# A change to a kernel

A Trainium2 kernel in raw Bass. Each change is traced through the code before it is run; then its result is given, and at the end why.

## The inputs

From the reference program:

~~~python
D_MODEL = 1024
BATCH = 1
SEQ = 256
DEPTH = 2
POOL_WINDOWS = (2, 4, 8, 16)
POOL_GROUP = 128
POOL_WIDTH = POOL_GROUP * len(POOL_WINDOWS)
ATTN_HEADS = 8
HEAD_DIM = 64
ATTN_WIDTH = ATTN_HEADS * HEAD_DIM
MOBA_BLOCK = 256
MOBA_TOPK = 3
Q_CHUNK = 64
RNN_BLOCKS = 10
RNN_BLOCK = 128
RNN_WIDTH = RNN_BLOCKS * RNN_BLOCK
RNN_CONV = 4
RG_C = 8.0
D_FF = 2816
FFN_CONV = 3
EPS = 1e-6
NEG_INF = -1e30
N_EVEN = (DEPTH + 1) // 2
N_ODD = DEPTH // 2
DEPTH_2 = 1
N_BRANCH = 4
D_MIX = D_MODEL // N_BRANCH
HEAD_A = 64
H_A = D_MIX // HEAD_A
LORA_W = 32
LORA_A = 32
LORA_V = 32
LORA_G = 64
LNX_EPS = 64e-5
CHUNK = 128
GROUP_B = 64
G_B = D_MIX // GROUP_B
CONV_K = 3
GROUP_D = 16
G_D = D_MIX // GROUP_D
N_STATE = 64
D_FF_2 = 4 * D_MODEL
LN_EPS = 1e-5
A_COLS = 3 * D_MIX + LORA_W + LORA_A + LORA_G
B_COLS = 2 * D_MIX
C_COLS = 3 * D_MIX
D_COLS = D_MIX
GATE_COLS = N_BRANCH * D_MODEL
OFF_B = A_COLS
OFF_C = OFF_B + B_COLS
OFF_D = OFF_C + C_COLS
OFF_G = OFF_D + D_COLS
def setup_inputs(seed=0):
    out = dict(first_inputs(seed))
    for name, value in second_inputs(seed + 1).items():
        if name != "x":
            out[name + "_2"] = value
    return out
def setup_inputs(seed=0):
    import zlib
    import numpy as np
    out = dict(_drawn_inputs(seed))
    spreads = {}
    factors = {'pa_q_gain': 5.107,
     'pa_k_gain': 5.546,
     'rg_conv_b': 2.992,
     'rg_b_a': 64.0,
     'rg_b_x': 47.717,
     'ffn_conv_b': 5.204,
     'rwkv_w2_2': 8.0,
     'rwkv_a0_2': 8.0,
     'rwkv_a2_2': 4.32,
     'rwkv_kk_2': 26.56,
     'rwkv_ka_2': 6.289,
     'rwkv_rk_2': 3.112,
     'rwkv_lnx_w_2': 8.0,
     'rwkv_lnx_b_2': 64.0,
     'sg_ln_w_2': 8.0,
     'sg_ln_b_2': 64.0,
     'sg_bs_2': 7.443,
     's5_a_re_2': 64.0,
     's5_a_im_2': 64.0,
     's5_b_re_2': 64.0,
     's5_b_im_2': 64.0,
     's5_c_re_2': 64.0,
     's5_c_im_2': 64.0,
     's5_log_dt_2': 64.0}
    for name, (base, spread) in spreads.items():
        noise = np.random.default_rng([zlib.crc32(name.encode()), seed]).standard_normal(out[name].shape)
        drawn = base * np.exp(spread * noise) if base else spread * noise
        out[name] = __import__('jax').numpy.asarray(drawn.astype(out[name].dtype))
    for name, factor in factors.items():
        out[name] = (out[name] * factor).astype(out[name].dtype)
    return out
~~~

## The kernel

This version passes the check below. Parts that the changes do not touch are left out, as marked.

~~~python
from contextlib import ExitStack
import concourse.bass as bass
import numpy as np
from concourse import mybir
F32 = mybir.dt.float32
F32R = mybir.dt.float32r
ALU = mybir.AluOpType
ACT = mybir.ActivationFunctionType
AX = mybir.AxisListType.X
MUL, ADD, SUB, MAX, MIN = ALU.mult, ALU.add, ALU.subtract, ALU.max, ALU.min
T = 256
TWO_PI = 6.283185307179586
ROUND = 12582912.0
VECS = [
    ("norm_mix0", 8), ("norm_mix1", 8), ("norm_ffn0", 8), ("norm_ffn1", 8), ("pool_scale", 4),
    ("q_gain", 1), ("k_gain", 1), ("rg_cw", 40), ("rg_cb", 10), ("rg_ba", 10), ("rg_bx", 10),
# ... lines 17 to 61 left out
    st = np.zeros((128, 4, 8))
    for j in range(4):
        st[:, j] = (2 * j + i // 64)[:, None] == np.arange(8)[None, :]
    c["cmask"] = st.reshape(128, 32)
    return [np.concatenate([np.asarray(c[n], np.float32) for n, _ in names], 1) for names in (CONSTS, CONSTS2)]
def split8(nk):
# ... lines 68 to 74 stand in the diff
    [("ffn_w_in0", 0), ("ffn_w_in0", 22), ("ffn_w_in0", 1)],
    [("rg_w_in", 10), ("rg_w_in", 11), ("rg_w_in", 12)],
    [("ffn_w_in1", 0), ("ffn_w_in1", 22), ("ffn_w_in1", 1)],
# ... lines 78 to 84 stand in the diff
    3, ("V",), ("S", 6), ("P", 5), ("T", 4), 2, ("O", 0), ("S", 7), ("P", 6), ("T", 5), ("A",), 1, ("O", 1), ("P", 7), ("T", 6),
    ("A",), 0, ("T", 7), ("O", 2), ("G", 3), ("A",), ("G", 2), ("A",), ("O", 3), ("G", 1), ("A",), ("G", 0), ("A",),
]
def weight_order():
    o = []
    def whole(w, nk, ms):
        for m in ms:
# ... lines 92 to 106 left out
    for l in range(2):
# ... lines 108 to 113 left out
        if l == 0:
            for n in range(2):
                for m in range(10):
                    whole("rg_w_in", 8, (m + 10 - 10 * n,))
                    if m in ADA_RG[n]:
# ... lines 119 to 143 left out
class Signal:
# ... lines 145 to 148 left out
    def up(self, key, by=1):
        self.n += by
        self.at[key] = self.n
        return self.sem, by
    def alias(self, key):
        self.at[key] = self.n
    def wait_ge(self, e, key=None):
        if not Signal.dry:
            v, k = self.n if key is None else self.at[key], (id(e), id(self))
            if Signal.passed.get(k, 0) < v:
                Signal.passed[k] = v
                e.wait_ge(self.sem, v)
class Blank:
    def then_inc(self, *_):
        return self
# ... lines 164 to 167 left out
def build(nc, d, out):
    with ExitStack() as ctx:
        cnt = [0]
        def alloc(stack, name, shape, dt=F32):
            cnt[0] += 1
            return stack.enter_context(nc.sbuf_tensor(f"{name}_{cnt[0]}", shape, dt))
        def signal(name):
            return Signal(ctx.enter_context(nc.semaphore("s_" + name)))
        ps = [ctx.enter_context(nc.psum_tensor(f"ps{i}", [128, 512], F32)) for i in range(8)]
# ... lines 177 to 198 left out
        cf = alloc(ctx, "cf", [128, 8, 10])
# ... lines 200 to 231 left out
        gate = alloc(st, "gate", [128, 10, T])
        xr = alloc(st, "xr", [128, 10, T])
        rr = alloc(st, "rr", [128, 10, T])
        ii = alloc(st, "ii", [128, 10, T])
        yh = alloc(st, "yh", [128, 10, T], F32R)
        yl = alloc(st, "yl", [128, 10, T], F32R)
        wab = alloc(st, "wab", [128, 20, 128])
        xl = alloc(st, "xl", [128, 3, T])
        sc = alloc(st, "sc", [128, 4, T])
# ... lines 241 to 304 left out
        def P(name, i=0, n=1):
            return vec[:, VOFF[name] + i:VOFF[name] + i + n]
# ... lines 307 to 310 left out
        cfr = [cf[:, n, :] for n in range(8)]
# ... lines 312 to 326 left out
        gslot, turns, before, held = {}, 0, {}, [None] * 3
# ... lines 328 to 340 left out
        high, low, through = signal("high"), signal("low"), signal("through")
        square, sum_v, sum_g, stat = signal("square"), signal("sum_dve"), signal("sum_pool"), signal("stat")
        mean, root, scaled, hhigh, hlow = (signal(n) for n in ("mean", "root", "scaled", "hhigh", "hlow"))
# ... lines 344 to 348 left out
        rg_pe, rg_act, rg_dve, rg_pool = signal("rg_pe"), signal("rg_act"), signal("rg_dve"), signal("rg_pool")
# ... lines 350 to 355 left out
        where = {}
# ... lines 357 to 369 left out
        def tensor_program(e):
# ... lines 371 to 373 left out
            def mm(o, l, r, start=True, stop=True):
                return e.matmul(o, l, r, start=start, stop=stop)
            def take(key):
                while spin[0] % 8 in held:
                    spin[0] += 1
                b = spin[0] % 8
                spin[0] += 1
                if b in freed:
                    s, ev = freed.pop(b)
                    s.wait_ge(e, ev)
                held.add(b)
                where[key] = b
                return ps[b]
            def give(key, s, ev):
                b = where[key]
                held.discard(b)
                freed[b] = s, ev
# ... lines 391 to 405 left out
            def project(w, ms, n):
                linear(w, ms, lambda k: (hh[:, k, 0:T], hl[:, k, 0:T]), 8, lambda k: hlow.wait_ge(e, (n, "scaled", k)))
# ... lines 408 to 425 left out
            def stats(n):
# ... lines 427 to 429 left out
                square.wait_ge(e, (n, 7))
# ... lines 431 to 458 left out
            def mod_turn():
                r, ada["late"] = ada["late"], None
                if r is not None:
                    p = take(("mod", r))
                    ada_act.wait_ge(e, r)
                    for q in range(4):
                        t = e.transpose(p[:, q * 128:q * 128 + 128], mrow[:, q * 128:q * 128 + 128], ident)
                    t.then_inc(*ada_pe.up(r))
                    give(("mod", r), ada_dve, ("mod", r))
            def pool_attn():
# ... lines 469 to 478 left out
                def row_stats():
# ... lines 480 to 482 left out
                    square.wait_ge(e, (0, 7))
# ... lines 484 to 502 left out
                def spread(g):
                    p = take(("b", g))
# ... lines 505 to 510 left out
                def values():
                    for z in range(2):
                        p = take(("vt", z))
# ... lines 514 to 518 left out
                def pool_out(g):
                    p = take(("po", g))
# ... lines 521 to 524 left out
                def scores(hd):
                    j, r = hd // 2, 64 * (hd % 2)
                    p = take(("s", hd))
# ... lines 528 to 533 left out
                def turn_p(hd):
                    p = take(("t", hd))
# ... lines 536 to 540 left out
                def values_of(j):
                    p = take(("o", j))
# ... lines 543 to 557 left out
                def also(m):
                    if m == 2:
                        mod_turn()
                residual(1, "pa_w_out", 8, pair(pah, pal), lambda k: at_dve.wait_ge(e, ("pal", k)), also, (4, 5, 6, 3, 2, 7, 1, 0))
            def conv_ffn(l):
# ... lines 563 to 569 left out
                give((w, 2), ff_dve, (l, "u", 2))
                for m in range(2, 22):
                    if m > 2:
                        project(w, [m], n)
                        give((w, m), ff_dve, (l, "u", m))
                    project(w, [m + 22], n)
# ... lines 576 to 593 stand in the diff
                for m in range(3, 10):
                    if m == 3:
                        project("rg_w_in", [13, 14], 2)
                    elif m > 4:
                        project("rg_w_in", [m + 10], 2)
                    give(("rg_w_in", m + 10), rg_dve, ("x", m))
                    for i in RI[m]:
                        ri(i)
                    if m in ADA_RG[0]:
# ... lines 603 to 610 stand in the diff
                        ri(i)
                outs = [take(("rg_w_out", m)) for m in range(8)]
                at = [(k, m) for k in range(8) for m in range(8)] + [(k, m) for m in range(8) for k in (8, 9)]
                for k, m in at:
                    c = number["rg_w_out", 0, k]
                    j = turn[c] % NS
                    low.wait_ge(e, c)
                    rg_dve.wait_ge(e, ("yl", k))
                    o, a, z = outs[m][:, 0:T], whi[j][:, m, :], wlo[c % NR][:, m, :]
                    mm(o, a, yh[:, k, :], k == 0, False)
                    mm(o, a, yl[:, k, :], False, False)
                    t = mm(o, z, yh[:, k, :], False, k == 9)
                    if k == 9:
                        t.then_inc(*rg_pe.up(("out", m)))
# ... lines 625 to 627 left out
            def y_of(m, n):
                c = number["yw", m, YW[n][0]]
                p = take(("yw", m, n))
# ... lines 631 to 637 left out
            def mixers():
# ... lines 639 to 653 left out
                def merge(m, n):
                    c = 19 + 8 * n + m
                    project("w_in", [c], 4)
                    give(("w_in", c), mx_act, ("gate", m, n))
                    if n:
                        y_of(m, n)
                def sg():
                    p = take("sg_mean")
# ... lines 662 to 667 left out
                    p = take("sg_var")
# ... lines 669 to 674 left out
                    p = take("sg_turn")
# ... lines 676 to 682 left out
                    for j in range(2):
                        p = take(("sg_mix", j))
# ... lines 685 to 892 left out
        def scalar_program(e):
            split = [0]
            ada = [0]
            def act(o, i, func, scale=1.0, bias=0.0, acc=None):
                return e.activation(o, i, func, bias=bias, scale=scale, accum_out=acc)
# ... lines 898 to 911 left out
            def out_of(w, m, nk=8):
                through.wait_ge(e, tail(w, m, nk))
                return ps[where[w, m]][:, 0:T]
# ... lines 915 to 930 left out
            def high_of_h(n, m):
                last_h = {1: ("pa_w_in", 0), 2: ("ffn_w_in0", 43), 3: ("rg_w_in", 9), 4: ("ffn_w_in1", 43), 5: ("w_in", 26)}
                if n and m == 0:
                    through.wait_ge(e, tail(*last_h[n]))
                    if n > 3:
                        ada_dve.wait_ge(e, "gsc")
                        sh = mod[:, 24 * (n - 4):24 * (n - 4) + 8].unsqueeze(2).to_broadcast([128, 8, 2])
                        act(hh[:, :, T:T + 2], sh, ACT.Copy).then_inc(*hhigh.up((n, "shift")))
                act(hh[:, m, 0:T], x[:, m, :], ACT.Copy, gain(n, m)).then_inc(*hhigh.up((n, m)))
            def h_tiles(n):
                stats(n)
                for k in range(8):
# ... lines 943 to 951 left out
                    act(hh[:, k, 0:T], r, ACT.Copy).then_inc(*hhigh.up((n, "scaled", k)))
# ... lines 953 to 964 left out
            def mod_step():
# ... lines 966 to 970 left out
                if k == 7:
# ... lines 972 to 974 left out
                    act(mrow[:, :], ps[where["ada", r]][:, :], ACT.Copy).then_inc(*ada_act.up(r))
            def s5_params():
                dt, mag, ph = cpar[0], cpar[2], cpar[3]
                act(dt, P("s_ldt", 0, 8), ACT.Exp).then_inc(*par_act.up("dt"))
                par_dve.wait_ge(e, "mag")
                act(mag, mag, ACT.Exp).then_inc(*par_act.up("mag"))
# ... lines 981 to 999 left out
            def pool_attn():
# ... lines 1001 to 1003 left out
                def column(c):
                    feed(tail("pa_w_in", c))
                    if 3 < c < 12:
# ... lines 1007 to 1009 left out
                        act(sq[:, a, :], out_of("pa_w_in", c), ACT.Square).then_inc(*at_act.up(("sq", c)))
                        at_dve.wait_ge(e, "gq")
                        act(qk[:, c - 4, :], out_of("pa_w_in", c), ACT.Copy, gq[:, :] if c < 8 else P("k_gain")).then_inc(*at_act.up(("qk", c - 4)))
                    elif c > 11:
                        act(vf[:, c - 12, :], out_of("pa_w_in", c), ACT.Copy).then_inc(*at_act.up(("v", c - 12)))
                    if c == 8:
                        stats(0)
                        at_dve.wait_ge(e, "var")
                        act(tk[:, 1, :], tk[:, 0, :], ACT.Sqrt).then_inc(*at_act.up("root"))
                def sums(g):
                    at_dve.wait_ge(e, ("hm", g))
                    act(iv[:, g, :], iv[:, g, :], ACT.Sqrt).then_inc(*at_act.up(("hr", g)))
                    if g == 0:
                        act(cpar[15], P("c", 0, 8), ACT.Sigmoid).then_inc(*ada_act.up("sig"))
                def spread(g):
# ... lines 1025 to 1027 left out
                    for z in range(2):
                        i = iv[:, g, z * 8:z * 8 + 8].rearrange("p (j s) -> p j s", j=2)[:, :, 2:4].unsqueeze(3).to_broadcast([128, 2, 2, 64])
                        t = act(ivk[:, z, :, :].rearrange("p j (s d) -> p j s d", s=2), i, ACT.Copy)
                    t.then_inc(*at_act.up(("ivk", g)))
                def values():
                    for z in range(2):
                        at_dve.wait_ge(e, "tk")
                        at_pe.wait_ge(e, ("vt", z))
                        act(vt[:, z, :], ps[where["vt", z]][:, :], ACT.Copy, tk[:, 1, 2 * z:2 * z + 1]).then_inc(*at_act.up(("vt", z)))
                def scores(hd):
                    s = sm[:, hd, :]
                    at_dve.wait_ge(e, ("max", hd))
                    act(L[:, hd, 0:128], L[:, hd, 0:128], ACT.Exp, bias=s[:, 0:1], acc=s[:, 2:3])
                    act(L[:, hd, 128:384], L[:, hd, 128:384], ACT.Exp, bias=s[:, 1:2], acc=s[:, 3:4]).then_inc(*at_act.up(("exp", hd)))
                def turn_p(hd):
                    at_pe.wait_ge(e, ("t", hd))
                    act(PT[:, hd, :], ps[where["t", hd]][:, 0:384], ACT.Copy).then_inc(*at_act.up(("PT", hd)))
                def pool_out(g):
                    at_pe.wait_ge(e, ("po", g))
                    act(pah[:, g, :], ps[where["po", g]][:, 0:T], ACT.Copy, P("pool_scale", g)).then_inc(*at_act.up(("pah", g)))
                def values_of(j):
                    at_pe.wait_ge(e, ("o", j))
                    act(pah[:, 4 + j, :], ps[where["o", j]][:, 0:T], ACT.Copy).then_inc(*at_act.up(("pah", 4 + j)))
# ... lines 1051 to 1057 left out
            def conv_ffn(l):
# ... lines 1059 to 1066 left out
                def behind(m):
                    if m >= 2:
                        k = m - 2
                        ff_dve.wait_ge(e, (l, "mul", k))
                        act(hidh[l][:, k, :], zg_[:, k % 3, :], ACT.Copy).then_inc(*ff_act.up((l, "hi", k)))
                    if 1 <= m <= 22:
# ... lines 1073 to 1075 left out
                        act(z, z, ACT.Gelu_apprx_tanh).then_inc(*ff_act.up((l, "gelu", k)))
                for m in range(22):
# ... lines 1078 to 1080 left out
                    else:
                        feed(tail(w, m))
                        last_tap(zu_, "u", m, out_of(w, m), m)
# ... lines 1084 to 1086 left out
                    else:
                        feed(tail(w, m + 22))
                        last_tap(zg_, "g", m + 22, out_of(w, m + 22), m)
# ... lines 1090 to 1094 left out
                def also(m):
                    next(steps, None)
                    if l == 0 and m == 3:
                        rg_dve.wait_ge(e, "c1")
                        act(cfr[1], cfr[1], ACT.Exp).then_inc(*rg_act.up("c1"))
                residual(2 * l + 2, f"ffn_w_out{l}", 22, also)
            def rglru():
                stat.wait_ge(e, 2)
                e.dma_start(wab[:, :, :], d["rg_wab"]).then_inc(*wab_in.up("all", 16))
                h_tiles(2)
                def last_tap(m):
                    if m < 3:
                        rg_dve.wait_ge(e, ("lift", m))
# ... lines 1108 to 1140 stand in the diff
                    for i in RI[m]:
# ... lines 1142 to 1162 stand in the diff
                            gather(3, m)
                            high_of_h(3, m)
                    feed(number["rg_w_out", 0, k])
                feed(first(3))
            def mixers():
# ... lines 1168 to 1174 left out
                def column(m):
                    feed(tail("w_in", m))
                    if m < 7:
                        o = lo_[:, :] if m == 6 else (fr, fk, fv)[m // 2][:, m % 2, :]
                        rw_dve.wait_ge(e, ("lift", m) if m in lifted else "omu")
                        act(o, lifted[m] if m in lifted else out_of("w_in", m), ACT.Copy, omu[:, m:m + 1]).then_inc(*rw_act.up(("mix", m)))
                    elif m < 11:
                        act((gu, gv)[(m - 7) // 2][:, (m - 7) % 2, :], out_of("w_in", m), ACT.Gelu_apprx_tanh).then_inc(*sg_act.up(("in", m - 7)))
                    elif m < 15:
                        act((cb, cc_)[(m - 11) // 2][:, (m - 11) % 2, :], out_of("w_in", m), ACT.Copy).then_inc(*sv_act.up(("in", m - 11)))
# ... lines 1185 to 1188 left out
                    else:
                        act(yd[:, m - 17, :], out_of("w_in", m), ACT.Copy).then_inc(*s5_act.up(("u", m - 17)))
                def merge(m, n):
                    c = 19 + 8 * n + m
                    feed(tail("w_in", c))
                    if n == 0:
                        s5_dve.wait_ge(e, ("turned back", m))
                        act(ga[:, m, :], out_of("w_in", c), ACT.Sigmoid).then_inc(*mx_act.up(("gate", m, 0)))
# ... lines 1197 to 1201 left out
                    act(gt[i], out_of("w_in", c), ACT.Sigmoid).then_inc(*mx_act.up(("gate", m, n)))
                    c = number["yw", m, YW[n][0]]
                    feed(c)
                    if n == 3:
# ... lines 1206 to 1208 left out
                        act(gt[j], ps[where["yw", m, n]][:, T:2 * T], ACT.Sigmoid).then_inc(*mx_act.up(("glu", m)))
                def gather_branches(m):
                    feed(number["yw", m, 0])
                    mx_dve.wait_ge(e, ("merged", m))
                    act(mgh[:, m, :], ga[:, m, :], ACT.Copy).then_inc(*mx_act.up(("mh", m)))
                def sg():
                    yield
                    sg_dve.wait_ge(e, "var")
                    act(me[:, 0, :], me[:, 0, :], ACT.Sqrt).then_inc(*sg_act.up("root"))
                    yield
                    sg_pe.wait_ge(e, "turn")
                    act(gvT[:, :, :], ps[where["sg_turn"]][:, :].rearrange("p (z c) -> p z c", z=2), ACT.Copy).then_inc(*sg_act.up("turn"))
                    yield
                    yield
                def s5():
                    for _ in range(9):
                        yield
                    for hf in range(2):
                        s5_dve.wait_ge(e, ("y", hf))
                        act(yd[:, hf, :], yd[:, hf, :], ACT.Gelu_apprx_tanh).then_inc(*s5_act.up("y"))
                    yield
                def rwkv():
                    rw_dve.wait_ge(e, ("shift", 6))
                    act(lo_[0:32, :], lo_[0:32, :], ACT.Tanh).then_inc(*rw_act.up("tanh"))
                    act(lo_[64:128, :], lo_[64:128, :], ACT.Sigmoid).then_inc(*rw_act.up("lg_in"))
                    yield
                    rw_pe.wait_ge(e, "lora")
                    for j in range(2):
                        o = slice(j * T, j * T + T)
                        act(ld[:, j, :], ps[where["lw"]][:, o], ACT.Sigmoid, bias=P("w0", j)).then_inc(*rw_act.up(("lw", j)))
                        act(aa[:, j, :], ps[where["la"]][:, o], ACT.Sigmoid, bias=P("a0", j)).then_inc(*rw_act.up(("la", j)))
                    rw_act.alias("lw")
                    rw_act.alias("la")
                    act(fg, ps[where["lg"]][:, 0:512].rearrange("p (j t) -> p j t", j=2), ACT.Copy).then_inc(*rw_act.up("lg"))
                    yield
                    rw_dve.wait_ge(e, "en")
                    act(en[:, :], en[:, :], ACT.Exp).then_inc(*rw_act.up("en"))
                    act(Rt[:, :, :], cs[:, :, :], ACT.Exp).then_inc(*rw_act.up("rt"))
                    rw_dve.wait_ge(e, "ld")
                    rw_act.wait_ge(e, "rt")
                    act(cs[:, :, :], cs[:, :, :], ACT.Exp, -1.0).then_inc(*rw_act.up("cs"))
                    act(ld, ld, ACT.Exp).then_inc(*rw_act.up("ld"))
# ... lines 1251 to 1253 left out
                    act(fe, ps[where["kk"]][:, 0:512].rearrange("p (j t) -> p j t", j=2), ACT.Sqrt).then_inc(*rw_act.up("kk"))
# ... lines 1255 to 1257 left out
                    for nm, dst in (("b", BT), ("k", KT), ("v", VT)):
                        rw_pe.wait_ge(e, ("T", nm))
                        act(dst[:, :, :], ps[where["T", nm]][:, 0:512].rearrange("p (z c) -> p z c", z=2), ACT.Copy).then_inc(*rw_act.up(("T", nm)))
# ... lines 1261 to 1263 left out
                    for lv in range(1, 6):
                        for z in range(2):
                            rw_pe.wait_ge(e, ("Q", lv, z))
                            act(Q[:, z, :, :], ps[where["Q", lv, z]][:, :].rearrange("p (h t) -> p h t", h=4), ACT.Copy).then_inc(*rw_act.up(("Q", lv, z)))
                        yield
                        yield
                    for z in range(2):
                        rw_pe.wait_ge(e, ("U0", z))
                        act(U0[:, z, :], ps[where["U0", z]][:, 0:256], ACT.Copy).then_inc(*rw_act.up(("U0", z)))
                    yield
                    for c in range(4):
# ... lines 1275 to 1278 left out
                        act(SA[rows, z, :], ps[where["SA", c]][rows, 0:256], ACT.Copy).then_inc(*rw_act.up(("SA", c)))
# ... lines 1280 to 1282 left out
                    for j in range(2):
                        rw_pe.wait_ge(e, ("o", j))
                        act(o_[:, j, :], ps[where["wkv", j]][:, 0:T], ACT.Copy).then_inc(*rw_act.up(("o", j)))
# ... lines 1286 to 1288 left out
                    act(fe, fe, ACT.Sqrt).then_inc(*rw_act.up("ln_root"))
# ... lines 1290 to 1302 left out
            def relu_ffn():
                stat.wait_ge(e, 5)
                h_tiles(5)
                def high_of(m):
                    ff_act.wait_ge(e, (2, "sq", m))
                    act(hid2h[:, m, :], zz[:, m % 4, :], ACT.Copy).then_inc(*ff_act.up((2, "hi", m)))
                for m in range(32):
                    feed(tail("ffn_w1", m))
                    r = zz[:, m % 4, :]
                    if m < 3:
                        ff_dve.wait_ge(e, (2, "lift", m))
                        act(r, r, ACT.Relu, bias=shw[:, m:m + 1]).then_inc(*ff_act.up((2, "relu", m)))
                    else:
                        if m > 3:
                            ff_dve.wait_ge(e, (2, "lo", m - 4))
                        act(r, out_of("ffn_w1", m), ACT.Relu).then_inc(*ff_act.up((2, "relu", m)))
# ... lines 1319 to 1326 left out
            act(dmy[:, :], dmy[:, :], ACT.Sqrt).then_inc(*at_act.up("dummy"))
# ... lines 1328 to 1352 left out
        def vector_program(e):
            split = [0]
            ada = {"n": 0, "late": None}
            def tt(o, a, b, op):
                return e.tensor_tensor(o, a, b, op)
            def ts(o, a, s1, s2, op0, op1=None):
                return e.tensor_scalar(o, a, s1, None, op0) if s2 is None else e.tensor_scalar(o, a, s1, s2, op0, op1)
            def stt(o, a, s, b, op0, op1):
                return e.scalar_tensor_tensor(out=o, in0=a, scalar=s, in1=b, op0=op0, op1=op1)
            def low_of(lo, src, hi):
                return tt(lo, src, hi.bitcast(F32), SUB)
# ... lines 1364 to 1375 left out
            def out_of(w, m, nk=8):
                through.wait_ge(e, tail(w, m, nk))
                return ps[where[w, m]][:, 0:T]
# ... lines 1379 to 1440 left out
            def mod_turn():
                r, ada["late"] = ada["late"], None
                if r is not None:
                    o = mod[:, 16 * r:16 * r + 16].rearrange("p (g q) -> p g q", q=4)
                    a_ = P("ada_b", 16 * r, 16).rearrange("p (g q) -> p g q", q=4)
                    ada_pe.wait_ge(e, r)
                    i_ = ps[where["mod", r]][:, :].rearrange("p (q g s) -> p g q s", g=4, s=32)[:, :, :, 0]
                    tt(o, i_, a_, ADD).then_inc(*ada_dve.up(("mod", r)))
# ... lines 1449 to 1453 left out
            def s5_params():
# ... lines 1455 to 1469 left out
                for v in (c1, c2, TWO_PI - c1 - c2):
                    par_dve.wait_ge(e)
                    stt(c[6], c[7], -v, c[6], MUL, ADD).then_inc(*par_dve.up(("off", v)))
# ... lines 1473 to 1515 left out
                for n in range(8):
# ... lines 1517 to 1524 left out
                    stt(a, C("iota"), c[14][:, n:n + 1], a, MUL, ADD).then_inc(*par_dve.up(("a", n)))
# ... lines 1526 to 1533 left out
            def pool_attn():
                ts(gq[:, :], P("q_gain"), 0.125, None, MUL).then_inc(*at_dve.up("gq"))
                def column(c):
                    feed(tail("pa_w_in", c))
                    if c < 4:
                        mean.wait_ge(e, ("rst", 0))
                        tt(u[:, c, 16:], out_of("pa_w_in", c), rst[:, :], MUL).then_inc(*at_dve.up(("u", c)))
                    if c == 8:
                        row_stats()
                def row_stats():
# ... lines 1544 to 1549 left out
                    root.wait_ge(e, 0)
                    e.reciprocal(rst[:, :], rst[:, :]).then_inc(*mean.up(("rst", 0)))
                    at_act.wait_ge(e, "root")
# ... lines 1553 to 1572 left out
                def scores(hd):
# ... lines 1574 to 1578 left out
                    stt(L[:, hd, 0:128], p[:, 0:128], iv[:, g, a:a + 1], dms[hd][:, 0:128], MUL, ADD)
                    stt(L[:, hd, 128:384], p[:, 128:384], iv[:, g, 8 + a:9 + a], dms[hd][:, 128:384], MUL, ADD).then_inc(*at_dve.up(("L", hd)))
# ... lines 1581 to 1590 left out
                def pool_out(g):
                    at_act.wait_ge(e, ("pah", g))
                    stt(pal[:, g, :], ps[where["po", g]][:, 0:T], P("pool_scale", g), pah[:, g, :].bitcast(F32), MUL, SUB).then_inc(*at_dve.up(("pal", g)))
                def values_of(j):
                    at_act.wait_ge(e, ("pah", 4 + j))
                    low_of(pal[:, 4 + j, :], ps[where["o", j]][:, 0:T], pah[:, 4 + j, :]).then_inc(*at_dve.up(("pal", 4 + j)))
# ... lines 1597 to 1602 left out
                def also(m):
                    next(steps, None)
                    if m == 2:
                        mod_turn()
                residual(1, "pa_w_out", 8, also)
            def decay():
                c = cfr
# ... lines 1610 to 1615 left out
                rg_act.wait_ge(e, "c1")
# ... lines 1617 to 1626 left out
                    rg_dve.wait_ge(e)
                    tt(c[3], c[3], c[2], MUL).then_inc(*rg_dve.up("c3"))
                    rg_dve.wait_ge(e)
                    ts(c[3], c[3], 1.0 / n, None, ADD).then_inc(*rg_dve.up("c3"))
                rg_dve.wait_ge(e)
                tt(c[3], c[3], c[1], MUL).then_inc(*rg_dve.up("c3"))
# ... lines 1633 to 1640 stand in the diff
            def conv_ffn(l):
                w = f"ffn_w_in{l}"
                zu_, zg_ = zu[l], zg[l]
                stat.wait_ge(e, 2 * l + 1)
                h_tiles(2 * l + 1)
                for i in range(3):
                    lift(zl[l][:, i, :], 2 * l + 1, i).then_inc(*ff_dve.up((l, "lift", i)))
                def taps(z, nm, m, src, slot):
                    ff_act.wait_ge(e, (l, nm, slot))
                    stt(z[:, slot % 3, 1:], src[:, 0:T - 1], P(f"ffn_cw{l}", 44 + m), z[:, slot % 3, 1:], MUL, ADD).then_inc(*ff_dve.up((l, nm, "mid", slot)))
                    ff_dve.wait_ge(e)
                    stt(z[:, slot % 3, 2:], src[:, 0:T - 2], P(f"ffn_cw{l}", m), z[:, slot % 3, 2:], MUL, ADD).then_inc(*ff_dve.up((l, nm, slot)))
                def behind(m):
                    if m >= 2:
                        k = m - 2
                        ff_act.wait_ge(e, (l, "hi", k))
                        low_of(hidl[l][:, k, :], zg_[:, k % 3, :], hidh[l][:, k, :]).then_inc(*ff_dve.up((l, "lo", k)))
                    if 1 <= m <= 22:
                        k = m - 1
                        z = zg_[:, k % 3, :]
                        ff_act.wait_ge(e, (l, "gelu", k))
                        tt(z, z, zu_[:, k % 3, :], MUL).then_inc(*ff_dve.up((l, "mul", k)))
                for m in range(22):
                    if m > 1:
                        feed(tail(w, m))
                    taps(zu_, "u", m, out_of(w, m) if m > 1 else zl[l][:, 2 * m, :], m)
                    if m:
                        feed(tail(w, m + 22))
                    taps(zg_, "g", m + 22, out_of(w, m + 22) if m else zl[l][:, 1, :], m)
# ... lines 1670 to 1675 stand in the diff
                    next(steps, None)
                    mod_turn()
                    if l == 0 and m in (2, 4):
                        next(decays)
                    if l == 1 and m == 0:
                        for n, nm in enumerate(("norm_mix2", "norm_ffn2")):
                            ada_dve.wait_ge(e)
                            stt(gsc[:, n, :], mod[:, 24 * n + 8:24 * n + 16], 1.0, P(nm, 0, 8), ADD, MUL).then_inc(*ada_dve.up("gsc"))
                residual(2 * l + 2, f"ffn_w_out{l}", 22, also)
            def rglru():
                stat.wait_ge(e, 2)
                def taps(m):
                    src = xl[:, m, :] if m < 3 else out_of("rg_w_in", m + 10)
                    rg_act.wait_ge(e, ("x", m))
                    for s in (1, 2, 3):
# ... lines 1691 to 1714 stand in the diff
                for m in range(3):
                    taps(m)
# ... lines 1717 to 1743 stand in the diff
                            add_to_x(3, m, ps[where["rg_w_out", m]][:, 0:T])
                            if m:
                                low_of_h(3, m - 1)
                        low_of_h(3, 7)
                    feed(number["rg_w_out", 0, k])
                feed(first(3))
            def mixers():
# ... lines 1751 to 1760 left out
                def column(m):
                    feed(tail("w_in", m))
                    if m < 7:
                        o = lo_[:, :] if m == 6 else (fr, fk, fv)[m // 2][:, m % 2, :]
                        p = lifted[m] if m in lifted else out_of("w_in", m)
                        rw_dve.wait_ge(e)
                        rw_act.wait_ge(e, ("mix", m))
                        stt(o[:, 1:], p[:, 0:T - 1], P("mu", m), o[:, 1:], MUL, ADD).then_inc(*rw_dve.up(("shift", m)))
                    elif 14 < m < 17:
                        j = m - 15
                        p = out_of("w_in", m)
# ... lines 1772 to 1775 left out
                        for s in (1, 2):
                            stt(y[:, s:], ci[:, 0:T - s], P("cw", (2 - s) * 2 + j), y[:, s:], MUL, ADD).then_inc(*sv_dve.up(("tap", j, s)))
                            sv_dve.wait_ge(e)
                        tt(y, y, cb[:, j, :], MUL).then_inc(*sv_dve.up("y"))
                def merge(m, n):
# ... lines 1781 to 1791 left out
                    mx_act.wait_ge(e, ("gate", m, n))
                    p = ps[where["yw", m, n]][:, 0:T]
                    if n == FIRST:
                        tt(pm[:, m, :], p, g, MUL).then_inc(*mx_dve.up(("prod", m, n)))
                        mx_dve.alias(("sum", m, n))
# ... lines 1797 to 1800 left out
                def gather_branches(m):
# ... lines 1802 to 1805 left out
                    mx_act.wait_ge(e, ("gate", m, 0))
# ... lines 1807 to 1809 left out
                    for k in {0: (), 7: (6, 7)}.get(m, (m - 1,)):
                        mx_act.wait_ge(e, ("mh", k))
                        low_of(mgl[:, k, :], ga[:, k, :], mgh[:, k, :]).then_inc(*mx_dve.up(("ml", k)))
                def sg():
# ... lines 1814 to 1824 left out
                    sg_act.wait_ge(e, "root")
                    e.reciprocal(me[:, 0, :], me[:, 0, :]).then_inc(*sg_dve.up("inv"))
                    sg_dve.wait_ge(e)
                    for j in range(2):
                        stt(gv[:, j, :], gv[:, j, :], P("sglw", j), me[:, 0, :], MUL, MUL).then_inc(*sg_dve.up(("norm", j)))
# ... lines 1830 to 1842 left out
                def s5():
# ... lines 1844 to 1861 left out
                    stt(cc[:, 1, :, :], cc[:, 1, :, :], -1.0, cd[:, 0, :, :], MUL, SUB).then_inc(*s5_dve.up("c"))
# ... lines 1863 to 1873 left out
                    for i in range(8):
# ... lines 1875 to 1895 left out
                        if i == 4:
                            s5_pe.wait_ge(e, ("y", 3))
                            stt(yd[:, 0, :], yd[:, 0, :], P("s_d", 0), ps[where["s5y", 0]][:, 0:T], MUL, ADD).then_inc(*s5_dve.up(("y", 0)))
                        yield
                    s5_pe.wait_ge(e, ("y", 7))
                    stt(yd[:, 1, :], yd[:, 1, :], P("s_d", 1), ps[where["s5y", 1]][:, 0:T], MUL, ADD).then_inc(*s5_dve.up(("y", 1)))
                    yield
                def rwkv():
# ... lines 1904 to 1916 left out
                    c4 = cs[:, :, :].rearrange("p j (c t) -> p (j c) t", t=64)
# ... lines 1918 to 2099 left out
                e.tensor_tensor(ii[:, m, :], ii[:, m, :], xr[:, m, :], MUL).then_inc(*rg_pool.up(("ix", m)))
# ... lines 2101 to 2153 left out
def lay(i):
# ... lines 2155 to 2180 left out
    o["rg_w_in"] = tiles(a["rg_w_in"][0])
# ... lines 2182 to 2196 left out
    sc = np.stack([a["s5_c_re_2"][0], a["s5_c_im_2"][0]]).reshape(2, 8, 2, 16, 64)
# ... lines 2198 to 2213 left out
~~~

## The check

Each version is built for the chip and then run in the instruction-level simulator with its race detector on. The run must end, and the outputs must be finite and agree with the reference within bounds. A version can fail by a data race, a semaphore race, a deadlock, NaN or inf, wrong values, a read of memory that it has not written, or a refusal by the build. The simulator fills memory that was never written with NaN and refuses most reads of bytes that still belong to an earlier tile. The race detector takes semaphore waits and drains, with what follows from them, as order. Queue order serves between TensorE's matmuls and transposes, except in the row-tile case below; on another engine it does not order a compute instruction's write after an earlier compute instruction's read, whatever the distance. It also counts as data races, when nothing orders them, two engines on one PSUM bank and 32-partition quadrant, reads included; two matmuls from different row tiles of one tiling mode into one bank and quadrant; and two Pool instructions in which different Q7 cores both read or both write the same 16 partitions, the cores being counted from each operand's start partition. A wait on an engine's compute instruction covers its earlier compute instructions. Most reads of SBUF or PSUM bytes last written under another tensor's name are refused, padding included.

## Change 1, to the kernel above

~~~diff
--- before.py
+++ after.py
@@ -68,7 +68,7 @@
     n = -(-nk // 8)
     return [nk // n + (i < nk % n) for i in range(n)]
 ADA_IN = ((), (2, 5, 8, 11, 14, 17, 19, 21))
-ADA_RG = ((5, 7, 9), (1, 3, 5, 7, 8))
+ADA_RG = ((5, 7, 9), (1, 3, 5, 7, 9))
 YW = ((0, 2), (2, 2), (4, 2), (6, 4))
 EARLY = [
     [("pa_w_in", 4)],
@@ -78,7 +78,8 @@
     [("w_in", 6), ("w_in", 2), ("w_in", 3)],
     [("ffn_w1", 0), ("ffn_w1", 1), ("ffn_w1", 2)],
 ]
-RI = ((), (), (), (), (), (), (0, 1), (2, 3), (4, 5), (6,), (7,), (8,), (9,)) + ((),) * 7
+RI = ((), (), (), (), (), (0, 1), (2,), (3, 4), (5,), (6, 7), (8, 9)) + ((),) * 9
+FOURS = ((0, 4), (4, 8), (8, 10))
 ATTN = [
     4, 8, 5, 9, 6, ("N", 0), 10, ("B", 0), 7, ("S", 0), 11, ("S", 1), ("P", 0), 12, ("N", 1), ("S", 2), ("P", 1), ("T", 0),
     13, ("B", 1), ("S", 3), ("P", 2), ("T", 1), ("A",), 14, ("S", 4), ("P", 3), ("T", 2), 15, ("S", 5), ("P", 4), ("T", 3), ("A",),
@@ -576,18 +577,19 @@
                     give((w, m + 22), ff_dve, (l, "g", m))
                     if m in ADA_IN[l]:
                         mod_step()
+                    if m == 4:
+                        mod_turn()
                 def also(m):
                     mod_turn()
                 residual(2 * l + 2, f"ffn_w_out{l}", 22, pair(hidh[l], hidl[l]), lambda k: ff_dve.wait_ge(e, (l, "lo", k)), also)
             def rglru():
                 def ri(m):
-                    p, p2 = take(("r", m)), take(("i", m))
+                    p = take(("ri", m))
                     wab_in.wait_ge(e, "all")
                     rg_dve.wait_ge(e, ("x", m))
                     mm(p[:, 0:T], wab[:, m, :], xr[:, m, :]).then_inc(*rg_pe.up(("r", m)))
-                    mm(p2[:, 0:T], wab[:, 10 + m, :], xr[:, m, :]).then_inc(*rg_pe.up(("i", m)))
-                    give(("r", m), rg_act, ("r", m))
-                    give(("i", m), rg_act, ("i", m))
+                    mm(p[:, T:2 * T], wab[:, 10 + m, :], xr[:, m, :]).then_inc(*rg_pe.up(("i", m)))
+                    give(("ri", m), rg_act, ("i", m))
                 early(2)
                 for m in range(3):
                     give(("rg_w_in", m + 10), rg_dve, ("lift", m))
@@ -603,8 +605,7 @@
                         mod_step()
                 for m in range(10):
                     project("rg_w_in", [m], 2)
-                    give(("rg_w_in", m), rg_act, ("gate", m))
-                    mod_turn()
+                    give(("rg_w_in", m), rg_act, ("gate" if m < 5 else "gelu", m))
                     if m in ADA_RG[1]:
                         mod_step()
                     for i in RI[m + 10]:
@@ -1108,33 +1109,32 @@
                     act(xr[:, m, :], xl[:, m, :] if m < 3 else out_of("rg_w_in", m + 10), ACT.Identity, P("rg_cw", 30 + m), P("rg_cb", m)).then_inc(*rg_act.up(("x", m)))
                 def ri(m):
                     rg_pe.wait_ge(e, ("r", m))
-                    act(rr[:, m, :], ps[where["r", m]][:, 0:T], ACT.Sigmoid, bias=P("rg_ba", m)).then_inc(*rg_act.up(("r", m)))
+                    act(rr[:, m, :], ps[where["ri", m]][:, 0:T], ACT.Sigmoid, bias=P("rg_ba", m)).then_inc(*rg_act.up(("r", m)))
                     rg_pe.wait_ge(e, ("i", m))
-                    act(ii[:, m, :], ps[where["i", m]][:, 0:T], ACT.Sigmoid, bias=P("rg_bx", m)).then_inc(*rg_act.up(("i", m)))
+                    act(ii[:, m, :], ps[where["ri", m]][:, T:2 * T], ACT.Sigmoid, bias=P("rg_bx", m)).then_inc(*rg_act.up(("i", m)))
                 for m in range(3):
                     last_tap(m)
-                def decays(ms):
-                    for m in ms:
-                        rg_pool.wait_ge(e, ("ix", m))
-                        rg_dve.wait_ge(e, "cf")
-                        act(xr[:, m, :], rr[:, m, :], ACT.Tanh, cfr[5][:, m:m + 1]).then_inc(*rg_act.up(("tanh", m)))
-                        if m > 3:
-                            rg_dve.wait_ge(e, ("size", m - 4))
-                        act(sc[:, m % 4, :], rr[:, m, :], ACT.Exp, cfr[6][:, m:m + 1]).then_inc(*rg_act.up(("square", m)))
-                        rg_act.wait_ge(e)
-                        act(rr[:, m, :], rr[:, m, :], ACT.Exp, cfr[4][:, m:m + 1]).then_inc(*rg_act.up(("decay", m)))
-                def roots(ms):
-                    for m in ms:
-                        rg_dve.wait_ge(e, ("size", m + 1))
-                        act(xr[:, m:m + 2, :], xr[:, m:m + 2, :], ACT.Sqrt).then_inc(*rg_act.up(("root", m)))
-                        rg_act.alias(("root", m + 1))
-                def gelus(ms):
-                    for m in ms:
-                        rg_act.wait_ge(e, ("gate", m))
-                        act(gate[:, m, :], gate[:, m, :], ACT.Gelu_apprx_tanh).then_inc(*rg_act.up(("gelu", m)))
+                def bends(g):
+                    a_, b_ = FOURS[g]
+                    rg_pool.wait_ge(e, ("ix", b_ - 1))
+                    rg_dve.wait_ge(e, ("decline", b_ - 1))
+                    act(xr[:, a_:b_, :], rr[:, a_:b_, :], ACT.Tanh).then_inc(*rg_act.up(("tanh", g)))
+                def decays(g):
+                    a_, b_ = FOURS[g]
+                    rg_act.wait_ge(e, ("tanh", g))
+                    act(rr[:, a_:b_, :], rr[:, a_:b_, :], ACT.Exp, -1.0).then_inc(*rg_act.up(("decay", g)))
+                def roots(g):
+                    a_, b_ = FOURS[g]
+                    rg_dve.wait_ge(e, ("size", g))
+                    act(xr[:, a_:b_, :], xr[:, a_:b_, :], ACT.Sqrt).then_inc(*rg_act.up(("root", g)))
+                def gelus():
+                    rg_act.wait_ge(e, ("gate", 4))
+                    act(gate[:, 0:5, :], gate[:, 0:5, :], ACT.Gelu_apprx_tanh).then_inc(*rg_act.up(("gelu", 0)))
+                    for m in range(1, 5):
+                        rg_act.alias(("gelu", m))
                 def high_of_y(m):
                     rg_dve.wait_ge(e, ("y", m))
-                    act(yh[:, m, :], gate[:, m, :], ACT.Copy).then_inc(*rg_act.up(("yh", m)))
+                    act(yh[:, m:m + 2, :], gate[:, m:m + 2, :], ACT.Copy).then_inc(*rg_act.up(("yh", m)))
                 for m in range(3, 10):
                     feed(tail("rg_w_in", m + 10))
                     last_tap(m)
@@ -1142,21 +1142,30 @@
                         ri(i)
                     if m in ADA_RG[0]:
                         mod_step()
+                bends(0)
                 for m in range(10):
                     feed(tail("rg_w_in", m))
-                    act(gate[:, m, :], out_of("rg_w_in", m), ACT.Copy).then_inc(*rg_act.up(("gate", m)))
+                    if m < 5:
+                        act(gate[:, m, :], out_of("rg_w_in", m), ACT.Copy).then_inc(*rg_act.up(("gate", m)))
+                    else:
+                        act(gate[:, m, :], out_of("rg_w_in", m), ACT.Gelu_apprx_tanh).then_inc(*rg_act.up(("gelu", m)))
                     if m in ADA_RG[1]:
                         mod_step()
                     for i in RI[m + 10]:
                         ri(i)
-                    decays({2: (0, 1, 2, 3), 3: (4, 5, 6), 4: (7, 8, 9)}.get(m, ()))
-                    roots({5: (0, 2), 6: (4, 6), 7: (8,)}.get(m, ()))
-                    gelus({7: (0, 1), 8: (2, 3, 4), 9: (5, 6, 7, 8, 9)}.get(m, ()))
-                    if m > 7:
-                        high_of_y(m - 8)
+                    if m < 2:
+                        bends(m + 1)
+                    for g in {1: (0, 1), 2: (2,)}.get(m, ()):
+                        decays(g)
+                    for g in {3: (0, 1), 4: (2,)}.get(m, ()):
+                        roots(g)
+                    if m == 5:
+                        gelus()
+                    if m > 6:
+                        high_of_y(2 * m - 14)
                 for k in range(10):
-                    if k < 8:
-                        high_of_y(k + 2)
+                    if k < 2:
+                        high_of_y(2 * k + 6)
                     if k == 9:
                         for m in range(8):
                             resid.wait_ge(e, (3, m))
@@ -1633,8 +1642,6 @@
                 rg_dve.wait_ge(e)
                 stt(c[3], c[3], 2.0, c[0], MUL, ADD).then_inc(*rg_dve.up("c3"))
                 rg_dve.wait_ge(e)
-                ts(c[4], c[3], -8.0, None, MUL).then_inc(*rg_dve.up("c4"))
-                ts(c[6], c[3], -16.0, None, MUL).then_inc(*rg_dve.up("c6"))
                 ts(c[5], c[3], 8.0, None, MUL).then_inc(*rg_dve.up("cf"))
                 yield
             decays = decay()
@@ -1670,6 +1677,8 @@
                     behind(m)
                     if m in ADA_IN[l]:
                         mod_step()
+                    if m == 6:
+                        mod_turn()
                 behind(22)
                 behind(23)
                 def also(m):
@@ -1691,24 +1700,33 @@
                         stt(xr[:, m, s:], src[:, 0:T - s], P("rg_cw", (3 - s) * 10 + m), xr[:, m, s:], MUL, ADD).then_inc(*rg_dve.up(("x", m, s)))
                         rg_dve.wait_ge(e)
                     rg_dve.alias(("x", m))
-                def sizes(ms):
-                    for m in ms:
-                        rg_act.wait_ge(e, ("square", m))
-                        stt(xr[:, m, :], sc[:, m % 4, :], 1.0, xr[:, m, :], ADD, MUL).then_inc(*rg_dve.up(("size", m)))
+                def decline(m):
+                    rg_act.wait_ge(e, ("r", m))
+                    rg_dve.wait_ge(e, "cf")
+                    ts(rr[:, m, :], rr[:, m, :], cfr[5][:, m:m + 1], None, MUL).then_inc(*rg_dve.up(("decline", m)))
+                def size(g):
+                    a_, b_ = FOURS[g]
+                    s_ = sc[:, 0:b_ - a_, :]
+                    rg_act.wait_ge(e, ("decay", g))
+                    tt(s_, rr[:, a_:b_, :], rr[:, a_:b_, :], MUL).then_inc(*rg_dve.up(("square", g)))
+                    rg_dve.wait_ge(e)
+                    stt(xr[:, a_:b_, :], s_, 1.0, xr[:, a_:b_, :], ADD, MUL).then_inc(*rg_dve.up(("size", g)))
+                def inputs(g):
+                    a_, b_ = FOURS[g]
+                    rg_pool.wait_ge(e, ("ix", b_ - 1))
+                    rg_act.wait_ge(e, ("root", g))
+                    tt(ii[:, a_:b_, :], ii[:, a_:b_, :], xr[:, a_:b_, :], MUL).then_inc(*rg_dve.up(("b", g)))
                 def scan(m):
-                    rg_act.wait_ge(e, ("root", m))
-                    rg_pool.wait_ge(e, ("ix", m))
-                    tt(ii[:, m, :], ii[:, m, :], xr[:, m, :], MUL).then_inc(*rg_dve.up(("b", m)))
-                    rg_dve.wait_ge(e)
-                    rg_act.wait_ge(e, ("decay", m))
+                    rg_dve.wait_ge(e, ("b", m // 4))
                     e.tensor_tensor_scan(xr[:, m, :], rr[:, m, :], ii[:, m, :], 0.0, MUL, ADD).then_inc(*rg_dve.up(("scan", m)))
                 def times_gate(m):
-                    rg_act.wait_ge(e, ("gelu", m))
-                    rg_dve.wait_ge(e)
-                    tt(gate[:, m, :], gate[:, m, :], xr[:, m, :], MUL).then_inc(*rg_dve.up(("y", m)))
+                    rg_act.wait_ge(e, ("gelu", m + 1))
+                    rg_dve.wait_ge(e, ("scan", m + 1))
+                    tt(gate[:, m:m + 2, :], gate[:, m:m + 2, :], xr[:, m:m + 2, :], MUL).then_inc(*rg_dve.up(("y", m)))
                 def low_of_y(m):
                     rg_act.wait_ge(e, ("yh", m))
-                    low_of(yl[:, m, :], gate[:, m, :], yh[:, m, :]).then_inc(*rg_dve.up(("yl", m)))
+                    low_of(yl[:, m:m + 2, :], gate[:, m:m + 2, :], yh[:, m:m + 2, :]).then_inc(*rg_dve.up(("yl", m)))
+                    rg_dve.alias(("yl", m + 1))
                 h_tiles(2)
                 for m in range(3):
                     lift(xl[:, m, :], 2, m).then_inc(*rg_dve.up(("lift", m)))
@@ -1717,27 +1735,32 @@
                 for m in range(3, 10):
                     feed(tail("rg_w_in", m + 10))
                     taps(m)
+                    for i in RI[m - 1]:
+                        decline(i)
                     if m in ADA_RG[0]:
                         mod_step()
                 for m in range(10):
                     feed(tail("rg_w_in", m))
-                    mod_turn()
+                    for i in RI[m + 9]:
+                        decline(i)
                     if m in ADA_RG[1]:
                         mod_step()
-                    sizes({2: (0, 1), 3: (2, 3, 4), 4: (5, 6, 7), 5: (8, 9)}.get(m, ()))
-                    for i in {6: (0, 1), 7: (2,), 8: (3,), 9: (4,)}.get(m, ()):
-                        scan(i)
+                    for g in {2: (0, 1), 3: (2,)}.get(m, ()):
+                        size(g)
+                    if m in (4, 5, 7):
+                        inputs({4: 0, 5: 1, 7: 2}[m])
+                    if 4 <= m < 9:
+                        scan(2 * m - 8)
+                        scan(2 * m - 7)
+                    if m > 5:
+                        times_gate(2 * m - 12)
                     if m > 7:
-                        times_gate(m - 8)
-                    if m == 9:
-                        low_of_y(0)
+                        low_of_y(2 * m - 16)
                 for k in range(10):
-                    if k < 5:
-                        scan(k + 5)
-                    if k < 8:
-                        times_gate(k + 2)
-                    if k < 9:
-                        low_of_y(k + 1)
+                    if k == 0:
+                        times_gate(8)
+                    if k < 3:
+                        low_of_y(2 * k + 4)
                     if k == 9:
                         for m in range(8):
                             rg_pe.wait_ge(e, ("out", m))
~~~

### Trace

1. Hunks in order.
 - `ADA_RG[1]` ends in 9, not 8.
 - `RI` is re-dealt, and `FOURS` groups tiles 0-3, 4-7, 8-9.
 - Tensor `conv_ffn` gains `mod_turn()` at m == 4.
 - Tensor `ri` puts both products in one bank, key `("ri", m)`, columns 0:T and T:2T, given back on `("i", m)`.
 - Tensor gate loop loses `mod_turn()`, and its give key becomes "gate" or "gelu".
 - Scalar `ri` reads the halves of `ps[where["ri", m]]`; decays, roots and gelus become grouped `bends`, `decays`, `roots`, `gelus`; `high_of_y` takes pairs.
 - Scalar gate loop is rescheduled, with Gelu straight from PSUM for m ≥ 5.
 - Vector `decay` drops c4 and c6.
 - Vector `conv_ffn` gains `mod_turn()` at m == 6.
 - Vector gets `decline`, `size`, `inputs`, and paired `times_gate` and `low_of_y`; its loops are rescheduled.

2. `ADA_RG` and `mod_turn`. Both `ADA_RG` rows hold 8 steps in total, as before, and the weight order reads the same table (`if m in ADA_RG[n]`). The eighth step now lies at m = 9, so its turn moves to `conv_ffn(1)`. Could a later round overwrite `late` first? `ADA_IN[1]` has 8 steps ending at 21, and the turns come at 4 (tensor) and 6 (vector). If rounds align as the `k == 7` line suggests, neither is overtaken. The setting of `late` is left out. Could the bank block? After the take at m = 4, tensor takes u5, g5, u6, g6 and so on from the other rotating banks. Vector needs only g6 to reach its turn, so the freed bank is served before it is due again. No cycle appears.

3. `RI` length: indices 0-4 empty, 5 to 10 filled, then 9 empties, 20 in all. Tensor `RI[m]` for m = 3..9 gives tiles 0-7, and `RI[10]` at gate m = 0 gives 8, 9. Vector `RI[m - 1]` for m = 3..9 gives declines 0-5; `RI[m + 9]` gives 6, 7 at m = 0 and 8, 9 at m = 1. Every tile is declined once, after scalar's `("r", m)`.

4. `ri` on tensor, tile 0, at m = 5:
`mm(p[:, 0:T], ...).then_inc(*rg_pe.up(("r", m)))`, then `mm(p[:, T:2 * T], ...).then_inc(*rg_pe.up(("i", m)))`.
With T = 256 fp32, the halves are bytes 0-1023 and 1024-2047 of one 2 KiB bank, all 128 partitions. Does the second `start=True` spoil the first product? The Trainium skill's PSUM page says it clears bits, not data, and nothing accumulates on the first half afterwards. Values are sound.

5. Scalar side of the same tile: `rg_pe.wait_ge(e, ("r", m))`, then `act(rr[:, m, :], ps[where["ri", m]][:, 0:T], ...)`, and only then `rg_pe.wait_ge(e, ("i", m))`. For tile 0 these are values 1 and 2 of `rg_pe`. At value 1 scalar may read the bank while the second matmul writes its other half. Does any earlier scalar wait cover the second matmul? At m = 5 scalar has waited, through `out_of`, on `tail("rg_w_in", 15)`. That projection precedes `ri(0)` on the tensor queue, so it covers neither matmul of `ri(0)`. `feed` is left out, but it runs at the top of the trip for that same tail, before `ri`. For tile 1, waiting on r (value 3) covers i of tile 0, not i of tile 1. The last tile, 9, is the same: values 19 and 20. Before the change the products had separate banks, so this early wait was harmless. The PSUM page of the Trainium skill says a TensorE write and a ScalarE read on one bank and quadrant collide even at disjoint columns, and the check counts that pair as a data race. The pair is unordered for every tile.

6. Scalar `bends(0)`: writes xr 0:4, which tensor and Pool read. `("decline", 3)` follows the r sigmoid of tile 3, and `("ix", 3)` is Pool's product, whose own lead-in line is left out. bends(1) at m = 0 needs decline 7, done by vector in the same trip from scalar's m = 9 work; bends(2) at m = 1 needs decline 9, which follows scalar's m = 0. No cycle.

7. `decays` overwrites rr with Exp of -rr after `("tanh", g)`, which covers the tanh reads of rr. The scale -1.0 on `8*c3*r` restores the dropped -8 factor, and squaring the result restores -16. `c[4]` and `c[6]` have no printed reader left in this stage.

8. `size(0)` then `size(1)` run back to back at m = 2. `size(0)` ends in an stt reading `sc[:, 0:4, :]`; `size(1)` begins with tt writing the same `sc`. Between them stands only `rg_act.wait_ge(e, ("decay", 1))`. Does decay 1 follow the first stt? Scalar issues `decays(0)` and `decays(1)` together at m = 1, waiting on tanh, not on size. The `rg_dve.wait_ge(e)` in `size(1)` comes after the write. Thus a vector write follows a vector read with no wait, and the stated check does not accept queue order for that. This is a second race, later in the run. `size(2)` at m = 3 waits on `rg_dve` for nothing about `sc` beforehand either, though `size(1)`'s middle wait already covers `size(0)`.

9. Remaining pairs. `scan(m)` waits `("b", m // 4)`; its write of xr follows `inputs`, which read xr, so it is ordered. `times_gate(0)` waits `("gelu", 1)`, an alias of the grouped gelu that scalar issues at m = 5; `times_gate(4)` waits gelu 5, which is earlier, but vector has already waited for the group. `low_of_y(m)` waits `("yh", m)` and aliases m + 1, so tensor's `("yl", k)` exists for all ten k. `high_of_y` runs at m = 7, 8, 9 for 0, 2, 4 and at k = 0, 1 for 6, 8, matching vector's order.

10. Weighing. The merged bank in `ri` is met first, at tile 0, and no printed wait orders scalar's read of columns 0:T against the second matmul into T:2T. The `sc` reuse in `size` is a second fault of the same kind. Values, `RI` indices and waits otherwise hold, and no cycle was found. The forecast is a data race, reported as a PSUM bank conflict between TensorE and ScalarE.

Verdict before the run: it fails with a data race (chance of passing: 4 in 100).

### Result

The version failed with a data race.

~~~text
PsumBankConflict: PSUM bank conflict (core 0): Activation READ(ps0) and the earlier PE WRITE(ps0) both use PSUM bank 0, partitions 0-31, and nothing orders them: the earlier instruction is PE instruction #2454 and engine Activation is only synchronized with PE instructions through #2453.
Prior Instruction I-8776 :  PE Matmult out=[dt.float32@ps0_set+256:[[512, 128], [1, 256]]] in=[dt.float32@xr_71_set:[[2560, 128], [1, 256]], dt.float32@wab_76_set+1280:[[2560, 128], [1, 128]]] start_tensor_calc=True stop_tensor_calc=True tile_size=(128, 128) tile_position=(0, 0)  update:S[s_rg_pe]++1
Current Instruction I-1542 : ACT Activation wait:S[s_rg_pe]>=1 out=[dt.float32@rr_72_set:[[2560, 128], [1, 256]]] in=[dt.float32@ps0_set:[[512, 128], [1, 256]], dt.float32@vec_2_set+88:[[607, 128], [1, 1]], 1, 0] func=ActivationFunctionType.Sigmoid  update:S[s_rg_act]++1
~~~

## Trying a fix

Step 5 found it: Activation waits `s_rg_pe>=1`, the r product of tile 0, while PE #2454 writes `ps0_set+256`, the i half. Scalar must await i before reading either half. Step 8's `sc` reuse also needs a vector wait before each group's first write.

~~~diff
--- before.py
+++ after.py
@@ -1109,7 +1109,6 @@
                     act(xr[:, m, :], xl[:, m, :] if m < 3 else out_of("rg_w_in", m + 10), ACT.Identity, P("rg_cw", 30 + m), P("rg_cb", m)).then_inc(*rg_act.up(("x", m)))
                 def ri(m):
-                    rg_pe.wait_ge(e, ("r", m))
+                    rg_pe.wait_ge(e, ("i", m))
                     act(rr[:, m, :], ps[where["ri", m]][:, 0:T], ACT.Sigmoid, bias=P("rg_ba", m)).then_inc(*rg_act.up(("r", m)))
-                    rg_pe.wait_ge(e, ("i", m))
                     act(ii[:, m, :], ps[where["ri", m]][:, T:2 * T], ACT.Sigmoid, bias=P("rg_bx", m)).then_inc(*rg_act.up(("i", m)))
                 for m in range(3):
@@ -1708,4 +1707,5 @@
                     a_, b_ = FOURS[g]
                     s_ = sc[:, 0:b_ - a_, :]
+                    rg_dve.wait_ge(e)
                     rg_act.wait_ge(e, ("decay", g))
                     tt(s_, rr[:, a_:b_, :], rr[:, a_:b_, :], MUL).then_inc(*rg_dve.up(("square", g)))
~~~

Waiting for `("i", m)` covers both matmuls before scalar opens the bank, and tensor issues both without needing that read, so no cycle arises. The new vector wait orders each `sc` write after the previous group's reads and asks only for earlier vector work. No semaphore count or space changes. The paired gate, scan and low-part waits look complete; the remaining risk lies in left-out Pool lines and the moved `mod_turn`. Chance of passing: 86 in 100.

The patched version passed the check.

The run confirms that the two hunks together pass the check; neither was tested alone, and the patched version was not run on a chip. By the printed waits they order both pairs, and they keep the shared bank and the grouping. The fault on `sc` rests on the code and the check's rule alone, since no message shows it; that a chip would go wrong there is not shown. Given up is the overlap of the r sigmoid with the i matmul. For `size(0)` the wait without a key orders no printed `sc` reuse; it only awaits earlier vector signals. The key `("r", m)` of `rg_pe` keeps no printed waiter.

## Why change 1 failed

The deciding rule is in the check and in the Trainium skill's PSUM page: a TensorE write and a ScalarE read may not meet in one bank and quadrant, disjoint columns included. Before the change, `p, p2` were two banks, so the early wait was safe. A chip would be harmed too: an overlap raises `PSUM_COLLISION`, and colliding reads mostly return wrong data (not run on a chip).

The trace in hindsight. Step 5 decided it, and the message shows the pair that it found. Step 8's second race, on `sc`, was not reached by the failing run. The patched version does not have it, since each `size` now waits for the earlier vector signals before its first write. For `size(2)` the open pair is its write after `size(1)`'s own `sc` read, and the same wait orders that. Step 2 on `mod_turn` leaned on left-out lines for where `late` is set; the simulator pass shows no deadlock there in the patched version. Step 6 left Pool's lead-in line unseen.

To carry over. When two matmul outputs are packed into one PSUM bank, check that each read by another engine is ordered, after or before, against every matmul that writes the same bank and 32-partition quadrant, and not only after the one that produced its own columns. Where all the matmuls are issued without awaiting the read, as here, the reader must wait for the last of them.
